# A change to a kernel

A Trainium2 kernel in Tile. Each change is traced through the code before it is run; then its result is given, and at the end why.

## The inputs

From the reference program:

~~~python
D_MODEL = 1024
BATCH = 1
SEQ = 512
DEPTH = 2
MEM_TOKENS = 256
N_BRANCH = 4
BRANCH_DIM = 512
CONV_DIM = 512
CONV_WIDTH = 3
DSA_HEADS = 8
DSA_HEAD_DIM = 64
IDX_HEADS = 8
IDX_DIM = 64
TOPK_MAX = 256
Q_BLOCK = 128
HG_HEADS = 4
HG_DK = 128
HG_DV = 128
HG_CHUNK = 64
MEM_HEADS = 4
MEM_HEAD_DIM = 128
ROPE_THETA = 500000.0
ROT_DIM = DSA_HEAD_DIM // 4
FFN_DIM = ((8 * D_MODEL // 3 + 255) // 256) * 256
EPS = 1e-6
SPLIT_SIZES = (CONV_DIM, CONV_DIM, CONV_DIM,
               DSA_HEADS * DSA_HEAD_DIM, DSA_HEAD_DIM, DSA_HEAD_DIM,
               IDX_HEADS * IDX_DIM, IDX_DIM, IDX_HEADS,
               HG_HEADS * HG_DK, HG_HEADS * HG_DK, HG_HEADS * HG_DV, HG_HEADS * HG_DV,
               MEM_HEADS * MEM_HEAD_DIM,
               N_BRANCH * D_MODEL)
IN_COLS = sum(SPLIT_SIZES)
kernel_name = 'hybrid_gated_conv_dsa_hgrn2_mem'
_drawn_inputs = setup_inputs
def setup_inputs(seed: int = 0) -> dict:
    key = jax.random.key(seed)
    ks = jax.random.split(key, 20)
    f32 = jnp.float32
    def nrm(k, shape, scale):
        return jax.random.normal(k, shape, f32) * scale
    def gain(k, shape):
        return 1.0 + 0.02 * jax.random.normal(k, shape, f32)
    return {
        'x': nrm(ks[0], (BATCH, SEQ, D_MODEL), 1.0),
        'mem': nrm(ks[1], (BATCH, MEM_TOKENS, D_MODEL), 1.0),
        'positions': jnp.broadcast_to(jnp.arange(SEQ, dtype=jnp.int32), (BATCH, SEQ)),
        'norm_mix': gain(ks[2], (DEPTH, D_MODEL)),
        'w_in': nrm(ks[3], (DEPTH, D_MODEL, IN_COLS), D_MODEL ** -0.5),
        'conv_w': nrm(ks[4], (DEPTH, CONV_WIDTH, CONV_DIM), CONV_WIDTH ** -0.5),
        'dsa_q_norm': gain(ks[5], (DEPTH, DSA_HEAD_DIM)),
        'dsa_k_norm': gain(ks[6], (DEPTH, DSA_HEAD_DIM)),
        'hgrn_lower_bounds': nrm(ks[7], (DEPTH, HG_HEADS * HG_DK), 0.5),
        'hgrn_out_norm': gain(ks[8], (DEPTH, HG_DV)),
        'mem_norm': gain(ks[9], (D_MODEL,)),
        'mem_w_kv': nrm(ks[10], (DEPTH, D_MODEL, 2 * MEM_HEADS * MEM_HEAD_DIM), D_MODEL ** -0.5),
        'mem_q_norm': gain(ks[11], (DEPTH, MEM_HEAD_DIM)),
        'mem_k_norm': gain(ks[12], (DEPTH, MEM_HEAD_DIM)),
        'w_lift': nrm(ks[13], (DEPTH, N_BRANCH, BRANCH_DIM, D_MODEL), BRANCH_DIM ** -0.5),
        'w_out': nrm(ks[14], (DEPTH, D_MODEL, D_MODEL), D_MODEL ** -0.5),
        'norm_ffn': gain(ks[15], (DEPTH, D_MODEL)),
        'ffn_w_up': nrm(ks[16], (DEPTH, D_MODEL, 2 * FFN_DIM), D_MODEL ** -0.5),
        'ffn_w_down': nrm(ks[17], (DEPTH, FFN_DIM, D_MODEL), FFN_DIM ** -0.5),
    }
def setup_inputs(seed=0):
    import zlib
    import numpy as np
    out = dict(_drawn_inputs(seed))
    spreads = {}
    factors = {'dsa_q_norm': 8.0,
     'dsa_k_norm': 8.0,
     'hgrn_lower_bounds': 4.192,
     'hgrn_out_norm': 5.98,
     'mem_norm': 8.0,
     'mem_q_norm': 8.0,
     'mem_k_norm': 8.0,
     'norm_ffn': 2.704}
    for name, (base, spread) in spreads.items():
        noise = np.random.default_rng([zlib.crc32(name.encode()), seed]).standard_normal(out[name].shape)
        drawn = base * np.exp(spread * noise) if base else spread * noise
        out[name] = __import__('jax').numpy.asarray(drawn.astype(out[name].dtype))
    for name, factor in factors.items():
        out[name] = (out[name] * factor).astype(out[name].dtype)
    return out
~~~

## The kernel

This version passes the check below. Parts that the changes do not touch are left out, as marked.

~~~python
import math
from contextlib import ExitStack
from itertools import chain
import numpy as np
import concourse.bass as bass
import concourse.tile as tile
from concourse import mybir
from concourse.masks import make_identity
from concourse._compat import with_exitstack
F32 = mybir.dt.float32
F32R = mybir.dt.float32r
I32 = mybir.dt.int32
# ... lines 13 to 17 left out
P = 128
S = 512
NT = S // P
# ... lines 21 to 27 left out
CH = 64
NCH = S // CH
# ... lines 30 to 61 left out
def hybrid_trunk(ctx: ExitStack, tc: tile.TileContext, x, mem, positions, norm_mix, w_in, conv_w,
# ... lines 63 to 66 left out
    consts = ctx.enter_context(tc.tile_pool(name="consts", bufs=1))
# ... lines 68 to 72 left out
    sp = start.enter_context(tc.tile_pool(name="start", bufs=1))
# ... lines 74 to 123 left out
    tri = consts.tile([P, P], U8, name="tri")
    dve.tensor_copy(tri, tri_f)
# ... lines 126 to 128 left out
    rows = sp.tile([P, P], F32, name="rows")
    rows_m = sp.tile([KD, P], F32, name="rows_m")
    nc.scalar.dma_start(rows_m, mem_norm.rearrange("(c p) -> c p", p=P))
    for lo, src in ((0, norm_mix.rearrange("l (c p) -> (l c) p", p=P)),
                    (16, norm_ffn.rearrange("l (c p) -> (l c) p", p=P))):
        nc.scalar.dma_start(rows[lo:lo + src.shape[0], :], src)
# ... lines 135 to 137 left out
    for hf in range(2):
        c = slice(hf * D // 2, (hf + 1) * D // 2)
# ... lines 140 to 147 left out
    def parameters():
        ps = tr_ps()
        pe.transpose(ps[:, :N_ROWS], rows[:N_ROWS, :], ident[:N_ROWS, :N_ROWS])
# ... lines 151 to 161 left out
    for lo, src in ((74, mem_q_norm), (76, mem_k_norm), (40, conv_w.rearrange("l w (c p) -> (l w c) p", p=P)),
                    (64, hgrn_lower_bounds.rearrange("l (c p) -> (l c) p", p=P)), (72, hgrn_out_norm)):
        nc.gpsimd.dma_start(rows[lo - 8:lo - 8 + src.shape[0], :], src)
# ... lines 165 to 193 left out
    class Chunk:
        def __init__(self, src, kt, n):
            self.kt, self.step = kt, min(kt, 1024 // n)
            self.parts = []
            for k in range(0, kt, self.step):
# ... lines 199 to 202 left out
                if len(src.shape) == 2:
                    loaded[0] = nc.sync.dma_start(raw, src[k * P:e * P].rearrange("(k p) n -> p k n", p=P))
                    raw_loads.append(loaded[0])
                    if len(raw_loads) == 2:
                        tc.add_manual_dep(mem_half.ins, loaded[0].ins.name, order, reason="weights first")
                    if keys:
                        tc.add_manual_dep(loaded[0].ins, keys.pop().ins.name, order, reason="keys first")
# ... lines 210 to 212 left out
                with tc.high_priority(offset=AHEAD):
# ... lines 214 to 218 left out
                    while len(self.parts) == 1 and before_second:
                        tc.add_manual_dep(i.ins, before_second.pop().ins.name, order, reason="probabilities first")
                    while behind:
                        tc.add_manual_dep(i.ins, behind.pop().ins.name, order, reason="accumulators first")
                    i2 = dve.tensor_sub(lo, raw, f(hi))
                    while low_after:
                        tc.add_manual_dep(low_after.pop().ins, i2.ins.name, order, reason="weights first")
                    while low_behind:
                        tc.add_manual_dep(i2.ins, low_behind.pop().ins.name, order, reason="operands first")
                    while after_hi:
                        tc.add_manual_dep(after_hi.pop().ins, i.ins.name, order, reason="weights first")
                    for a in after_two:
                        tc.add_manual_dep(a.ins, i.ins.name, order, reason="weights first")
                    for a in after_los:
                        tc.add_manual_dep(a.ins, i2.ins.name, order, reason="weights first")
# ... lines 234 to 244 left out
    def pair(a, k, s=slice(None)):
# ... lines 246 to 257 left out
    def tokens(w, a, t, ps, k0=0, kt=None, first=0):
        kt = w.kt if kt is None else kt
        for k in range(k0 + first, k0 + w.kt):
            mm3(ps, pair(a, k, slice(t * P, (t + 1) * P)), w.at(k - k0), k == 0, k == kt - 1)
    def tokens_wide(ws, a, kt, pss, first=0):
        k0 = 0
        for w in ws:
            for ks, _, _ in w.parts[0 if k0 else first:]:
                for t, ps in enumerate(pss):
                    for k in ks:
                        mm3(ps, pair(a, k0 + k, slice(t * P, (t + 1) * P)), w.at(k), k0 + k == 0, k0 + k == kt - 1)
            k0 += w.kt
    def mm3(ps, a, b, first, last, more=False, part=None):
# ... lines 271 to 273 left out
        if part != 1:
            made += [pe.matmul(ps, ah, bh, start=first, stop=False, skip_group_check=more),
# ... lines 276 to 331 left out
    def rope_tables():
# ... lines 333 to 345 left out
        dve.tensor_mul(r, pos[:, :, None].to_broadcast([P, NT, ROT // 2]), freqs[:, None, :].to_broadcast([P, NT, ROT // 2]))
# ... lines 347 to 375 left out
        for d, u, v, op in ((sin2, sn, cs, OP.add), (cos2, cs, sn, OP.subtract)):
            times(y2, u, qa)
            times(t1, v, q)
            y4, t4 = (x.rearrange("p (a b) -> p a b", b=ROT // 2)[:, :, None, :].to_broadcast([P, NT, 2, ROT // 2])
# ... lines 380 to 388 left out
    def mem_in_T():
        for c in range(KD):
# ... lines 391 to 396 left out
            if c == 2:
                tc.add_manual_dep(i.ins, i_hi.ins.name, order, reason="first operands first")
# ... lines 399 to 409 left out
        for t in range(2):
            sq = A(mem_sq, mem_in[:, t, :], AF.Square, scale=D ** -0.5, accum_out=mem_ss[:, t:t + 1])
            tc.add_manual_dep(sq.ins, i.ins.name, order, reason="operands first")
        rstd_into(mem_r, mem_ss, small, 2)
        dve.tensor_copy(mem_r4.rearrange("p (a b) -> p a b", b=2), mem_r[:, :, None].to_broadcast([P, 2, 2]))
        dve.tensor_mul(mem_r2, mem_r4, mem_r4)
    norms, keyed = [], {}
    def first_h():
# ... lines 418 to 422 left out
        for hf in range(2):
            i = nc.sync.dma_start(xin[:, 2 * hf:2 * hf + 2, :],
                                  x[0, hf * 2 * P:(hf + 1) * 2 * P, :].rearrange("(t p) d -> p t d", p=P))
            tc.add_manual_dep(i.ins, raw_loads[7 if hf else 5].ins.name, order, reason="weights first")
            for t in range(2 * hf, 2 * hf + 2):
                i = dve.scalar_tensor_tensor(x_sq, xin[:, t, :], 1.0 / D, xin[:, t, :], op0=OP.mult, op1=OP.mult,
                                             accum_out=xs[:, t:t + 1])
                if hf:
                    tc.add_manual_dep(i.ins, keyed[0, 0].ins.name, order, reason="keys first")
                if t == NT - 1:
                    after_los.append(i)
                    for e in kv_lows:
                        tc.add_manual_dep(i.ins, e.ins.name, order, reason="values first")
# ... lines 436 to 455 left out
    def mem_kv(l):
        kv = sp.tile([P, 4, 2, 2, MEM], F32R, name="kv", bufs=1)
        def products(c0):
# ... lines 459 to 462 left out
            for low in range(2 if split else 0):
                for t, ps in enumerate(pss):
                    for k in ks:
                        (ah, al), (bh, bl) = pair(mt, k, slice(t * P, (t + 1) * P)), ws[0].at(k)
                        for a, b in ((ah, bl),) if low else ((ah, bh), (al, bh)):
                            m = pe.matmul(ps, a, b, start=k == 0 and a is ah and not low, stop=False)
            if split:
                for i in turned_late:
                    tc.add_manual_dep(i.ins, m.ins.name, order, reason="products first")
            tokens_wide(ws, mt, KD, pss, first=1 if split else 0)
# ... lines 473 to 488 left out
        for t in range(2):
            m = r[:, 4 * t:4 * t + 4]
            dve.tensor_scalar(m, m, mem_r[:, t:t + 1], None, op0=OP.mult)
            keyed[l, 0] = dve.tensor_mul(kus[t], kus[t], m[:, :, None].to_broadcast([P, 4, P]))
# ... lines 493 to 553 left out
    def mixer(l, h, norms, cm):
# ... lines 555 to 654 left out
        def mem_branch(mp, y_m):
            r2 = small(NT, "r2", 1)
            dve.tensor_mul(r2, r_t, r_t)
            for q in range(2):
# ... lines 659 to 668 left out
                while norm_mms:
                    tc.add_manual_dep(norm_mms.pop().ins, made[-1].ins.name, order, reason="products first")
# ... lines 671 to 690 left out
                for j in range(2):
# ... lines 692 to 694 left out
                    for hf in range(2):
                        ps = at_ps()
                        for i in range(2):
                            s = slice((2 * hf + i) * P, (2 * hf + i + 1) * P)
# ... lines 699 to 721 left out
                        for b in range(2):
                            d = slice(b * P, (b + 1) * P)
                            mm3(py, (v[:, 0, d], v[:, 1, d]), (ph[:, b, :], pl[:, b, :]), b == 0, b == 1)
                        d = slice(hf * 2 * P, (hf + 1) * 2 * P)
# ... lines 726 to 737 left out
        with pool_("dsa") as dp:
# ... lines 739 to 743 left out
            def dots(ps, q, k, hh, t, n):
                s = slice(t * P, (t + 1) * P)
                return [pe.matmul(ps, q[:, hh, s], k[0][:, :n], start=True, stop=False),
                        pe.matmul(ps, q[:, hh, s], k[1][:, :n], start=False, stop=True)]
            def attend(t, dp2, y_b):
                n = (t + 1) * P
                s = slice(t * P, (t + 1) * P)
# ... lines 751 to 781 left out
                for q, pt in enumerate(pts):
                    c = slice(q * 2 * P, (q + 1) * 2 * P)
                    for b in range(t + 1):
                        for e in range(2):
                            i = pe.matmul(pv[e * HD:(e + 1) * HD, c], vt[:, b, :], pt[:, b, e * 2 * P:(e + 1) * 2 * P],
                                          start=b == 0, stop=b == t)
                            if q == 0 and b == 0:
                                tc.add_manual_dep(i.ins, turn.ins.name, order, reason="turns first")
# ... lines 790 to 795 left out
            with pool_("idx") as ip:
# ... lines 797 to 800 left out
                def rope(u, heads, t):
                    v = u[:, :, 0:ROT]
                    c = cos2[:, t:t + 1, :].to_broadcast([P, heads, ROT])
                    s = sin2[:, t:t + 1, :].to_broadcast([P, heads, ROT])
# ... lines 805 to 811 left out
                def headnorm(u, heads, gain):
# ... lines 813 to 818 left out
                    dve.tensor_mul(u, u, r[:, :, None].to_broadcast([P, heads, HD]))
                    dve.tensor_mul(u, u, gain[:, None, :].to_broadcast([P, heads, HD]))
                def heads_T(dst, h0, u, heads, t):
# ... lines 822 to 825 left out
                    s = slice(t * P, (t + 1) * P)
# ... lines 827 to 836 left out
                def twin(ps, t, c0, norm, dst):
# ... lines 838 to 846 left out
                    s = slice(t * P, (t + 1) * P)
# ... lines 848 to 872 left out
                def select(t):
# ... lines 874 to 885 left out
                    dve.copy_predicated(score[:, t * P:], future, neg.to_broadcast([P, P]))
# ... lines 887 to 912 left out
            hv = hvs.enter_context(pool_("hv", "left")).tile([P, NT, 512], F32, name="hv")
            with pool_("att", "left") as dp2:
                first_gates, first_dots, first_probs = [], [], []
                weave(chain(values(hv), lift(0, y_a, merged)), chain(*(attend(t, dp2, y_b) for t in range(NT))), R2)
                for i in first_dots:
                    tc.add_manual_dep(i.ins, first_gates[0].ins.name, order, reason="gates first")
        with pool_("hgrn") as hp:
            y_c = new_y()
            chunk_mult = hp.tile([P, NT, P], F32, name="chunk_mult")
            dve.memset(chunk_mult, 1.0)
            dve.memset(chunk_mult[:, :, 0:1], 0.0)
            chunk_mult = chunk_mult.rearrange("p a b -> p (a b)")
            a_buf = []
            for i in range(2):
                a_i = hp.tile([P, NT, P], F32, name=f"a_intra{i}")
                dve.memset(a_i, 0.0)
                a_buf.append(a_i)
            def c3(ap):
                return ap.rearrange("p (a b) -> p a b", b=CH)
            def tmp(name, bufs=HB):
                return hp.tile([P, S], F32, name=name, bufs=bufs)
            zs = {}
            def logits():
                for q in range(2):
                    for nm, base in (("zf", C_GF), ("zq", C_GQ), ("zg", C_GG)):
                        w = wchunk(w_in[l][:, base + q * 256:base + (q + 1) * 256], KD, 256)
                        for j, ps in enumerate(features(w, h, (0, 1))):
                            z = zs[nm, 2 * q + j] = tmp(nm, 2)
                            with tc.high_priority(offset=AHEAD):
                                dve.tensor_mul(z, ps, r_b)
                        yield
            def head(hh):
                z, zq, zg = (zs[nm, hh] for nm in ("zf", "zq", "zg"))
                e, ls = tmp("e"), tmp("ls")
                A(e, z, AF.Abs)
                A(e, e, AF.Exp, scale=-1.0)
                c = slice(hh, hh + 1)
                if l == 0:
                    A(e, e, AF.Ln, bias=one[:, 0:1])
                else:
                    A(e, e, AF.Ln, scale=inv[:, c], bias=inv[:, c])
                dve.scalar_tensor_tensor(ls, z, 0.0, e, op0=OP.min, op1=OP.subtract)
                dve.tensor_sub(z, ls, z)
                if l:
                    A(e, ls, AF.Abs, bias=nllb[:, c])
                    A(e, e, AF.Exp, scale=-1.0)
                    A(e, e, AF.Ln, bias=one[:, 0:1])
                    dve.scalar_tensor_tensor(ls, ls, llb[:, c], e, op0=OP.max, op1=OP.add)
                cum = tmp("cum")
                dve.tensor_tensor_scan(cum, chunk_mult, ls, 0.0, op0=OP.mult, op1=OP.add)
                cum3 = c3(cum)
                ref = cum3[:, :, CH // 2 - 1:CH // 2]
                ends = cum3[:, :, CH - 1]
                to_end, to_mid, dl = small(NCH, "to_end", 2), small(NT, "to_mid", 2), small(NT, "dl", 2)
                pairs = "p (a e) -> p a e"
                dve.tensor_sub(to_end.rearrange(pairs, e=2), ends[:, 1::2][:, :, None].to_broadcast([P, NT, 2]),
                               ref[:, :, 0].rearrange(pairs, e=2))
                dve.tensor_sub(to_mid, ends[:, 0::2], ref[:, 0::2, 0])
                A(dl, ends[:, 1::2], AF.Exp)
                cmr = tmp("cmr")
                dve.tensor_sub(c3(cmr), cum3, ref.to_broadcast([P, NCH, CH]))
                dve.tensor_sub(z, z, cmr)
                ks = tmp("ks")
                dve.tensor_add(c3(ks), c3(z), to_end[:, :, None].to_broadcast([P, NCH, CH]))
                k_mid = hp.tile([P, NT, CH], F32, name="k_mid")
                dve.tensor_add(k_mid, c3(z)[:, 0::2], to_mid[:, :, None].to_broadcast([P, NT, CH]))
                q_mid = hp.tile([P, NT, CH], F32, name="q_mid")
                dve.tensor_sub(q_mid, cum3[:, 1::2], ends[:, 0::2][:, :, None].to_broadcast([P, NT, CH]))
                A(z, z, AF.Exp)
                A(ks, ks, AF.Exp)
                A(k_mid, k_mid, AF.Exp)
                A(cmr, cmr, AF.Exp)
                A(q_mid, q_mid, AF.Exp)
                A(cum, cum, AF.Exp)
                sq_ = tmp("e")
                sigmoid(sq_, zq, sq_)
                dve.tensor_mul(zq, zq, sq_)
                dve.tensor_mul(cmr, cmr, zq)
                dve.tensor_mul(q_mid, q_mid, c3(zq)[:, 1::2])
                dve.tensor_mul(cum, cum, zq)
# ... lines 993 to 1002 stand in the diff
                pk = tr_ps()
                for t in range(NT - 1):
                    pe.transpose(pk[:, t * P:(t + 1) * P], ks[:, t * P:(t + 1) * P], ident)
                kst = hp.tile([P, NT - 1, P], F32, name="kst")
                A(kst, pk[:, :(NT - 1) * P].rearrange("p (a b) -> p a b", b=P), AF.Copy)
                st = hp.tile([P, NT - 1, P], F32, name="st")
                pu = tr_ps()
                for t in range(NT - 1):
                    pe.matmul(pu[:, t * P:(t + 1) * P], kst[:, t, :], hv[:, t, hh * P:(hh + 1) * P],
                              start=True, stop=True)
                for t in range(NT - 1):
                    u = pu[:, t * P:(t + 1) * P]
                    if t == 0:
                        A(st[:, 0, :], u, AF.Copy)
                    else:
                        dve.scalar_tensor_tensor(st[:, t, :], st[:, t - 1, :], dl[:, t:t + 1], u,
                                                 op0=OP.mult, op1=OP.add)
                po = at_ps()
                for t in range(NT):
                    s = slice(t * P, (t + 1) * P)
                    pe.matmul(po[:, s], hv[:, t, hh * P:(hh + 1) * P], am[:, t, :], start=True, stop=t == 0)
                    if t:
                        pe.matmul(po[:, s], st[:, t - 1, :], cum[:, s], start=False, stop=True)
                sg_ = tmp("d")
                sigmoid(sg_, zg, sg_)
                dve.scalar_tensor_tensor(zg, zg, col(72 + l), sg_, op0=OP.mult, op1=OP.mult)
                osq = tmp("e")
                A(osq, po, AF.Square)
                pm = tr_ps()
                if l == DEPTH - 1 and hh == H4 - 1:
                    pe.matmul(pm, ones_h, osq, start=True, stop=True)
                else:
                    column_means(pm, ones_hr, osq, *(hp.tile([P, S], F32R, name=nm) for nm in ("osq_hi", "osq_lo")))
                y, a = tmp("ls"), tmp("ks")
                dve.tensor_mul(zg, zg, po)
                rstd(y, pm, y, a)
                dve.tensor_mul(y, y, zg)
                A(y_c[0][:, hh, :], y, AF.Copy)
                dve.tensor_sub(y_c[1][:, hh, :], y, f(y_c[0][:, hh, :]))
                yield
            script(HG[l], {"z": logits(), "H": chain(*(head(hh) for hh in range(4))), "l": lift(1, y_b, merged)})
        hvs.close()
        res = cm.enter_context(pool_("res", "left"))
        xT = res.tile([P, KD, S], F32, name="xT")
        for c in range(KD):
            nc.sync.dma_start(xT[:, c, :], x_dram[:, c, :])
        with pool_("outp") as op:
            mg = (op.tile([P, KD, S], F32R, name="mg_hi"), op.tile([P, KD, S], F32R, name="mg_lo"))
            def last(m):
                A(mg[0][:, m, :], merged[:, m, :], AF.Copy)
                dve.tensor_sub(mg[1][:, m, :], merged[:, m, :], f(mg[0][:, m, :]))
            run(lift(2, y_c, merged, last))
            h2 = new_h()
            ssq2 = new_ssq()
            residual(xT, w_out[l], mg, KD, 256, h2, ssq2, lambda c: g_ffn(l, c), op if l == DEPTH - 1 else None)
        return h2, ssq2
    last_turn = []
    def residual(xT, w2d, a, kt, cols, h2, ssq2, gain, turn=None):
        def turned(m):
            ps = tr_ps()
            last_turn[:] = [pe.transpose(ps[:, t * P:(t + 1) * P], xT[:, m, t * P:(t + 1) * P], ident) for t in range(NT)]
            xt = turn.tile([P, NT, P], F32, name="xt", bufs=2)
            A(xt, ps.rearrange("p (a b) -> p a b", b=P), AF.Copy)
            nc.scalar.dma_start(xt_dram[:, :, m * P:(m + 1) * P], xt)
        for m0 in range(0, KD, cols // P):
            w = wchunk(w2d[:, m0 * P:m0 * P + cols], kt, cols)
            pss = [mm_ps() for _ in range(cols // P)]
            for js in ([range(cols // P)] if m0 + cols // P < KD else [[j] for j in range(cols // P)]):
                features(w, a, js, 0, kt, [pss[j] for j in js])
            for j in range(cols // P):
                m = m0 + j
                dve.tensor_add(xT[:, m, :], xT[:, m, :], pss[j])
                h_chunk(h2, ssq2, m, gain(m), xT[:, m, :])
                if turn is None:
                    nc.scalar.dma_start(x_dram[:, m, :], xT[:, m, :])
                else:
                    turned(m)
    class Pairs:
        def __init__(self, tiles):
            self.tiles = tiles
        def __getitem__(self, at):
            _, k, s = at
            return self.tiles[k // 2][:, k % 2 * 2:k % 2 * 2 + 2, :].rearrange("p a b -> p (a b)")[:, s]
# ... lines 1086 to 1113 left out
    C1, C2 = slice(512, 1024), slice(0, 512)
# ... lines 1115 to 1121 left out
    def follow(i, earlier):
        for e in earlier:
            tc.add_manual_dep(i.ins, e.ins.name, order, reason="additions first")
    first_split, lows = [], []
    def follow_all(later, i):
        for e in later:
            tc.add_manual_dep(e.ins, i.ins.name, order, reason="weights first")
# ... lines 1129 to 1140 left out
    def weight_sums(l, gate):
# ... lines 1142 to 1159 left out
        rows = ffn_w_down[l].rearrange("(i e p) n -> p i e n", e=2, p=P)
        def down_sums(*i):
            i = slice(*i)
            four([(wt_dram[l, :, i, j],) for j in range(4)], *((rows[:, i, e, c],) for c in (C1, C2) for e in range(2)))
# ... lines 1164 to 1176 left out
    def operands(fp, g0, g1, plain, n_ops):
# ... lines 1178 to 1195 left out
        dve.scalar_tensor_tensor(both, both, -1.0, s2[:, None, :].to_broadcast([P, 2, HALF]),
# ... lines 1197 to 1200 left out
    def down(fp, w2d, sums, idx, ops, evict, final, turns):
# ... lines 1202 to 1204 left out
        def prod(bank, i, o, b, start, stop, more=False, tiles=(0, 1)):
            hi, lo = ops[i]
            made = []
            for t in tiles:
                s = slice(t * P, (t + 1) * P)
# ... lines 1210 to 1218 left out
        rows = w2d.rearrange("(i e p) n -> p i e n", e=2, p=P)
        for i in range(n):
            p1, p2 = split(load(rows[:, idx[i], :, C1]))
            todo = [(ba, i, A11, p1, i == 0, i == n - 1), (bb, i, A12, p2, i == 0, i == n - 1)]
            made = [prod(*x) for x in (todo[::-1] if i == 0 and n == 3 else todo)]
            if i == 0 and n == 3:
                for m in (made[0] + made[1])[PAUSE:]:
                    tc.add_manual_dep(m.ins, turns[-1].ins.name, order, reason="turns first")
            if i == 1 and n == 4:
                for t in turns[:2 * NT]:
                    tc.add_manual_dep(made[0][0].ins, t.ins.name, order, reason="turns first")
        added = evict(ba, 0, C1) + evict(bb, 0, C1, True)
        done = []
        for b in range(0, 3 * n, 2):
# ... lines 1233 to 1238 left out
            for j in range(n):
                if b < 3 * j + 3 <= b + 2:
                    q5, q6, q4 = done[3 * j:3 * j + 3]
                    todo = [(bc, S1, q5, j == 0, False), (ba, S2, q6, False, True), (bb, A22, q4, j == 0, False)]
                    for bank, o, p, first, more in ([todo[1], todo[0], todo[2]] if j == n - 1 else todo):
                        prod(bank, j, o, p, first, j == n - 1, more)
        added = evict(ba, 0, C2) + evict(bc, 2, C2)
        while plain_low and added:
            tc.add_manual_dep(plain_low.pop().ins, added[-3].ins.name, order, reason="additions first")
# ... lines 1248 to 1250 left out
        for k in range(n):
            p7, p3 = split(load(sums[:, idx[k], SUM3:SUM3 + 1], rows[:, idx[k], 1:2, C2]),
# ... lines 1253 to 1285 left out
    def ffn(l, h, ssq):
# ... lines 1287 to 1292 left out
        with tc.tile_pool(name="ffn", bufs=1, reuse_waits="tile") as fp:
# ... lines 1294 to 1305 left out
            def product(bank, o, src, first):
                for e in range(2):
# ... lines 1308 to 1310 left out
                    for t, ps in enumerate(bank):
                        for j in range(2):
                            k = 2 * e + j
                            a = [where[o](x, k)[:, t * P:(t + 1) * P] for x in lefts]
                            i = mm3(ps, a, w[j], first and k == 0, k == 3, not first)[0]
                            while t and last_turn:
                                tc.add_manual_dep(i.ins, last_turn.pop().ins.name, order, reason="turns first")
# ... lines 1318 to 1380 left out
            def turned(us, j, name="fx", bufs=2, ps=None, after=()):
# ... lines 1382 to 1385 left out
                for e in after:
                    tc.add_manual_dep(i.ins, e.ins.name, order, reason="operands first")
# ... lines 1388 to 1406 left out
            for part, idx in enumerate(((10, 0, 1), (2, 3, 4, 5), (6, 7, 8, 9))):
# ... lines 1408 to 1422 left out
                def evict(bank, t0, cols, done=False, tail=False):
                    tail = final and tail
                    adds = []
                    with tc.high_priority(offset=2 * AHEAD):
                        if (t0, cols.start) not in touched:
                            touched.add((t0, cols.start))
                            for t, ps in enumerate(bank):
                                A(acc[:, t0 + t, cols], ps, AF.Copy, scale=-1.0 if cols is C2 else 1.0)
                            return adds
                        for t, ps in enumerate(bank):
                            for w in (slice(0, 256), slice(256, 512)) if tail else (slice(0, 512),):
                                c = slice(cols.start + w.start, cols.start + w.stop)
                                d = acc[:, t0 + t, c]
                                adds.append((dve.tensor_sub if cols is C2 else dve.tensor_add)(d, d, ps[:, w]))
# ... lines 1437 to 1476 left out
~~~

## The check

Each version is built for the chip and then run in the instruction-level simulator with its race detector on. The run must end, and the outputs must be finite and agree with the reference within bounds. A version can fail by a data race, a semaphore race, a deadlock, NaN or inf, wrong values, a read of memory that it has not written, or a refusal by the build. The simulator fills memory that was never written with NaN and refuses most reads of bytes that still belong to an earlier tile. Tile gives a tile its slot at its first write; tiles of one tag take their slots in the order in which the code first writes them, while other ready work may be reordered; a deadlock over slots is found when the kernel is built.

## Change 1, to the kernel above

~~~diff
--- before.py
+++ after.py
@@ -993,10 +993,10 @@
                 yield
                 pa = at_ps()
                 for t in range(NT):
-                    s = slice(t * P, (t + 1) * P)
-                    pe.matmul(pa[:, s], z[:, s], cmr[:, s], start=True, stop=True)
-                for t in range(NT):
-                    pe.matmul(pa[0:CH, t * P + CH:(t + 1) * P], k_mid[:, t, :], q_mid[:, t, :], start=True, stop=True)
+                    first, second = (slice(t * P + e * CH, t * P + (e + 1) * CH) for e in range(2))
+                    pe.matmul(pa[0:CH, first], z[:, first], cmr[:, first], start=True, stop=True)
+                    pe.matmul(pa[CH:P, second], z[:, second], cmr[:, second], start=True, stop=True)
+                    pe.matmul(pa[0:CH, second], k_mid[:, t, :], q_mid[:, t, :], start=True, stop=True)
                 am = a_buf[hh % 2]
                 dve.copy_predicated(am, tri[:, None, :].to_broadcast([P, NT, P]),
                                     pa.rearrange("p (a b) -> p a b", b=P))
~~~

### Trace

1. One hunk, in `head`. It removes the `[:, s]` product per `t` and the second loop. It adds three products per `t` into `pa`: rows 0:64 × `first`, rows 64:128 × `second`, rows 0:64 × `second`. The tag behind `at_ps()`, `am = a_buf[hh % 2]`, and the `copy_predicated` are unaltered.

2. Slices. For t=0, `first` is 0:64 and `second` is 64:128. For t=2 they are 256:320 and 320:384. For t=3 they are 384:448 and 448:512. All stay within 512 fp32 columns, one 2 KiB bank.

3. Operand legality. `z[:, first]` is [128, 64], so M=64, and `cmr[:, first]` gives N=64; the output `pa[0:CH, first]` is 64 × 64. `pa[CH:P, second]` starts at partition 64. The Trainium skill's TensorE page allows an output start of 0/32/64/96 that sets the column tile, and the kernel's `pv[e * HD:(e + 1) * HD, c]` uses the same start. `k_mid[:, t, :]` and `q_mid[:, t, :]` are both [128, 64]. Shapes agree.

4. Do the `start=True` flags destroy a result? By the skill's PSUM page, such a matmul clears bits, not data, over the bank and the quadrants written. Every added product is a complete group over all 128 contraction rows, with `stop=True`, and none accumulates afterwards. Cleared bits therefore cost nothing, and data from earlier products remains.

5. Can the two column halves collide on the array? All six quadrant/column combinations use the full row span, K=128, so there are no distinct row tiles. The page's collision between TensorE writes concerns different row tiles. MATMULs also start and complete in program order there. This closes.

6. Values of the written blocks. Before, rows 0:64 × `second` were written from `z`/`cmr` and then overwritten by `k_mid`/`q_mid`; now only the latter is written. Rows 0:64 × `first` and rows 64:128 × `second` hold the same dot products as before. These three blocks are equal to the old ones.

7. Which part of `pa` has no writer? Per t the block is 128 × 128. Rows 0:64 are covered in both column halves; rows 64:128 are covered only in `second`. Rows 64:128 × `first` had their sole writer in the removed `pe.matmul(pa[:, s], z[:, s], cmr[:, s], ...)`. For t=0 that is partitions 64–127, columns 0–63; for t=3 it is columns 384–447. Four 64 × 64 blocks are left unwritten in each head, with hh=0 and hh=3 alike.

8. Who reads them? `dve.copy_predicated(am, tri[:, None, :].to_broadcast([P, NT, P]), pa.rearrange("p (a b) -> p a b", b=P))`. The source pattern names all 128 partitions and all 512 columns, including the four holes. Nothing between the products and this copy writes `pa`; the hunk shows the lines to be adjacent.

9. Does the mask close it? Rows of `pa` are keys and columns queries, so rows 64:128 × `first` are keys later than their queries. The lines that build `tri_f` are left out, but causality implies zero there, and `a_buf` is set to 0.0 in advance. The value of `am` would then stay 0 in that block, so no wrong number or NaN reaches `po`. The mask selects what is written to `am`, however; the instruction's source operand still streams the whole pattern, and the Trainium skill does not say that masked elements are not read.

10. What do the hole bytes hold? `pa` takes a PSUM slot at its first product. The same `at_ps()` serves `mem_branch` earlier and `po` within each head, so the slot for later heads has been used by earlier tiles. The holes are then bytes an earlier tile wrote, and the new tile has not claimed them by a write. If some slot was fresh, they would be never written. Either case meets the check's rule on reads.

11. Remaining neighbours. The copy follows all products in `pa` as a tile dependency, so no ordering is lost. `am` is read whole in `pe.matmul(po[:, s], ..., am[:, t, :], ...)`, and its holes stay at the memset's 0.0. `z`, `cmr`, `k_mid` and `q_mid` are still fully produced, and no slot request moves.

12. Weighing. Arithmetic and legality hold, and the masked values should be harmless. The fault met on every schedule is the copy's read of four unwritten 64 × 64 blocks of `pa`. The forecast is a refusal of that read in the first head; the remaining doubt is whether a predicated read is judged only where the mask is set.

Verdict before the run: it reads memory that it has not written, or goes out of bounds (chance of passing: 23 in 100).

### Result

The version read memory that it had not written, or went out of bounds.

~~~text
RuntimeError: Attempt to read data for psum tensor at_5116 (id: 248) accessed memory that's potentially conflicting with
  - at_4548 (line 94, id: 227)
~~~

## Trying a fix

Steps 7, 8 and 10 found it: `at_5116` (id 248) is the `pa` that `copy_predicated` reads whole; its unwritten blocks still belong to `at_4548` (line 94, id 227). A repair can write rows 64:128 of `first`; widening that product does so and leaves the copy alone.

~~~diff
--- before.py
+++ after.py
@@ -995,5 +995,5 @@
                 for t in range(NT):
                     first, second = (slice(t * P + e * CH, t * P + (e + 1) * CH) for e in range(2))
-                    pe.matmul(pa[0:CH, first], z[:, first], cmr[:, first], start=True, stop=True)
+                    pe.matmul(pa[:, first], z[:, t * P:(t + 1) * P], cmr[:, first], start=True, stop=True)
                     pe.matmul(pa[CH:P, second], z[:, second], cmr[:, second], start=True, stop=True)
                     pe.matmul(pa[0:CH, second], k_mid[:, t, :], q_mid[:, t, :], start=True, stop=True)
~~~

All 128 rows of `first` now come from one product, and the two half-row products fill `second`, so four tiles cover all 512 columns with each element written once. Values equal those of the kernel before the change, and no tile is added. The remaining risk is the fp32 product whose output starts at partition 64, with `start=True` products sharing the bank; each group is complete in itself, so this should hold. Chance of passing: 90 in 100.

The patched version passed the check.

The pass confirms that filling rows 64:128 of `first` is enough, and that the products starting at partition 64 build and agree. The patch cures the fault; it was not run on a chip. It gives up the narrowing of one product: keys later than their queries are multiplied again in that block. The code shows another place to mend, the operands of `copy_predicated`. No run tested the three products apart.

## Why change 1 failed

The deciding rule is the check's own: most reads of bytes that still belong to an earlier tile are refused, this copy's among them. A product claims only the blocks that it writes, and the mask does not exempt the rest of the copy's source from the read. Before the change the product over `pa[:, s]` wrote every row and column that the copy takes.

On a chip (not run) the stale words would probably be masked off: keys later than their queries, if `tri` is causal. The lines that fill `tri_f` are left out, so harm is not settled.

The trace in hindsight. The forecast of a refused read was right. Steps 7 and 8 decided it, and they hold. The result settles step 12's doubt, "whether a predicated read is judged only where the mask is set": blocks that step 9 expects to be masked were judged, and the patched version, which keeps the copy as it was, passes. It also settles step 10's alternatives for the reported read: an earlier tile's bytes, not a fresh slot. Step 12's "in the first head" is not confirmed, because the message prints no head. Step 9 rested on the left-out `tri_f` lines, and step 10's `mem_branch` reuse is only partly printed.

To carry over. When a full-tile matmul is replaced by block products, list the blocks written and compare them with the access pattern of every later read; in this simulator a masked `copy_predicated` source counts as read in full.
